# A change to a kernel

A Trainium2 kernel in Tile. Each change is traced through the code before it is run; then its result is given, and at the end why.

## The inputs

From the reference program:

~~~python
D_MODEL = 1024
BATCH = 1
SEQ = 128
DEPTH = 1
DEC_BATCH = 1
DEC_SEQ = 2048
PAST_LEN = 256
GRID_W = 64
D_MIX = D_MODEL
D_REC = D_MIX // 2
D_POOL = D_MIX - D_REC
REC_HEADS = 4
REC_DK = D_REC // REC_HEADS
REC_DV = D_REC // REC_HEADS
CHUNK = 32
POOL_WINDOWS = (2, 4, 8, 16)
POOL_GROUPS = len(POOL_WINDOWS)
POOL_GW = D_POOL // POOL_GROUPS
D_IN = 5 * D_REC + D_POOL
D_FF = -(-8 * D_MODEL // (3 * 256)) * 256
DEEPNORM_ALPHA = (2.0 * DEPTH) ** 0.25
DEEPNORM_BETA = (8.0 * DEPTH) ** -0.25
LN_EPS = 1e-5
RMS_EPS = 1e-6
kernel_name = "hymba_hgrn2_pool_dit_step"
_first_inputs = setup_inputs
_narrow_inputs = setup_inputs
~~~

The reference program's inputs, by name, type and shape:

~~~text
x_prompt: float32 [1, 128, 1024]
x_sample: float32 [1, 2048, 1024]
state_hgrn_fwd: float32 [1, 1, 4, 128, 128]
state_hgrn_bwd: float32 [1, 1, 4, 128, 128]
c: float32 [1, 1024]
c_ctx: float32 [1024]
w_mod: float32 [1, 1024, 6144]
b_mod: float32 [1, 6144]
w_in: float32 [1, 1024, 3072]
lb_fwd_raw: float32 [2, 512]
lb_bwd_raw: float32 [2, 512]
hgrn_norm_g: float32 [1, 128]
pool_w: float32 [1, 4, 128, 128]
pool_scale: float32 [1, 512]
w_out: float32 [1, 1024, 1024]
ln1_g: float32 [1, 1024]
ln1_b: float32 [1, 1024]
w_ffn_gate: float32 [1, 1024, 2816]
w_ffn_up: float32 [1, 1024, 2816]
w_ffn_down: float32 [1, 2816, 1024]
ln2_g: float32 [1, 1024]
ln2_b: float32 [1, 1024]
~~~

## The kernel

This version passes the check below. Parts that the changes do not touch are left out, as marked.

~~~python
from contextlib import ExitStack
import concourse.bass as bass
import concourse.tile as tile
from concourse import mybir
from concourse._compat import with_exitstack
F32 = mybir.dt.float32
F32R = mybir.dt.float32r
I32 = mybir.dt.int32
AF = mybir.ActivationFunctionType
ALU = mybir.AluOpType
PSUM = bass.MemoryType.PSUM
DRAM = bass.MemoryType.DRAM
P = 128
D = 1024
KT = 8
NS = 16
NT = 17
T = NT * P
H = 4
DFF = 2816
NF = DFF // P
ALPHA = 2.0 ** 0.25
LN_EPS = 1e-5
RMS_EPS = 1e-6
POOLW = (2, 4, 8, 16)
GR, GC = 32, 64
WINS = [(0, 3), (3, 3), (6, 3), (9, 3), (12, 3), (15, 2)]
NW = 3 * P
LAG = 1
DP = 400
FK = 4
WB = 6
RB3 = 6
LA = 5
EP = 2
EW = 3
XP = 400
PADD = (1, 1, 1, 1)
PLO = (0, 0, 0, 0, 0, 0, 0)
# ... lines 40 to 43 left out
VB = 6
XB = 1
YB = 2
VG = ((0, 1), (2,))
TL = 6
UQ = lambda nc: nc.scalar
UB = 6
PL = 2
PS = 20
MS = 0
MP = 0
WOP = False
YLP = True
NOWV = 2
EC = (1, 1, 1, 1, 1, 3)
TT = (0, 1, 1, 1, 1, 0)
PO = (0, 0)
HB = 9
RB = {"zk": 6, "sq": 5}
OWIN = [(0, 3), (3, 3), (6, 3), (9, 3), (12, 3), (15, 2)]
SBS = [(0, 384), (768, 384), (1536, 320)]
NP = NF // 2
PCS = [[[(0, b + h * n, n)] for h in range(2)] for b, n in SBS[:2]]
PCS.append([[(0, 1536 + 256 * h, 256), (256, NS * P + 64 * h, 64)] for h in range(2)])
DWIN = [(0, 4), (4, 4), (8, 4), (12, 3), (15, 2)]
def f(ap):
    return ap.bitcast(F32)
@with_exitstack
def body(ctx: ExitStack, tc: tile.TileContext, xT, x, wmT, bmT, cc, w_in, w_v, w_u, lbf, lbb, ng, pw, ps,
# ... lines 73 to 75 left out
    V, A, G, PE, SY = nc.vector, nc.scalar, nc.gpsimd, nc.tensor, nc.sync
    dram = ctx.enter_context(tc.tile_pool(name="dram", bufs=1, space=DRAM))
    sq_d = dram.tile([H, P, T], F32, name="sq_d")
    v_d = dram.tile([T, H * P], F32, name="v_d")
    ob_d = dram.tile([H, P, NT, P], F32, name="ob_d")
    u_d = dram.tile([H, P, T], F32, name="u_d")
    y_d = [dram.tile([KT, P, n * P], F32, name=f"y_d{w}") for w, (_, n) in enumerate(WINS)]
    h2_d = [[dram.tile([KT, P, n], F32, name=f"h2_d{i}{h}") for h in range(2)] for i, (_, n) in enumerate(SBS)]
    t_d = [[dram.tile([4, P, n], F32, name=f"t_d{i}{q}") for q in range(4)] for i, (_, n) in enumerate(SBS)]
    x1_d = dram.tile([T, D], F32, name="x1_d")
    act_d = dram.tile([NF, P, T], F32, name="act_d")
    cp = ctx.enter_context(tc.tile_pool(name="const", bufs=1))
    ident = cp.tile([P, P], F32, name="ident")
    ones = cp.tile([P, P], F32, name="ones")
    V.memset(ones, 1.0)
    mhalf = cp.tile([P, 4], F32, name="mhalf")
    V.memset(mhalf, -0.5)
    mod = cp.tile([P, 2, 48], F32, name="mod")
    bm = cp.tile([P, 48], F32, name="bm")
    def split(hi, lo, src, pool=False, after=None):
        c_ = A.activation(hi, src, AF.Copy)
        if after is not None:
            order(c_, after)
        if pool:
            G.tensor_tensor(lo, src, f(hi), op=ALU.subtract)
        else:
            V.tensor_tensor(lo, src, f(hi), op=ALU.subtract)
    def mm3(out, w, m, start, stop):
        PE.matmul(out, w[0], m[0], start=start, stop=False)
        PE.matmul(out, w[0], m[1], start=False, stop=False)
        PE.matmul(out, w[1], m[0], start=False, stop=stop)
    def gate_row(o_, dgp, pps, i, j0, nm):
        for hh in range(2):
            ps_ = pps(f"gbp{nm}{hh}")
            for j in range(4):
                dg = dgp.tile([P, P], F32, tag="dg", name=f"dg{nm}{hh}{j}", bufs=1)
                c_ = j0 + 4 * hh + j
                V.tensor_scalar(dg, ident, mod[:, i, c_:c_ + 1], None, op0=ALU.mult)
                PE.matmul(ps_[:, j * P:j * P + P], ones, dg, start=True, stop=True)
            A.activation(o_[:, hh * 512:hh * 512 + 512], ps_, AF.Copy)
    R = "tile"
    keep = tc.keep_in_program_order
    def order(later, earlier):
        tc.add_manual_dep(later.ins, earlier.ins.name,
                          mybir.DependencyInfo(mybir.DependencyClass.NoSync, mybir.DependencyReason.DATA),
                          reason="function table order")
    sg = ExitStack()
    wst = sg.enter_context(tc.tile_pool(name="wst", bufs=2, reuse_waits=R))
    sa = ExitStack()
    sw = ExitStack()
    wA = sw.enter_context(tc.tile_pool(name="wA", bufs=16, reuse_waits=R))
    with ExitStack() as sx:
        hp = sx.enter_context(tc.tile_pool(name="hp", bufs=HB, reuse_waits=R))
        xp = sx.enter_context(tc.tile_pool(name="xp", bufs=3, reuse_waits=R))
        sB = ExitStack()
        cbp = sB.enter_context(tc.tile_pool(name="cbp", bufs=1, side="right", reuse_waits=R))
        cbt = [cbp.tile([P, D], F32, name=f"cb{i}") for i in range(2)]
        def cond(i):
            SY.dma_start(cbt[i], cc[i:i + 1, :].broadcast_to([P, D]))
            A.activation(cbt[i], cbt[i], AF.Silu)
        cond(0)
        def modcol(wt, j, i, jk=None):
            if jk is None:
                jk = cbp.tile([P, D], mybir.dt.bfloat16, tag="jkg", name=f"jk{j}_{i}")
            return V.scalar_tensor_tensor(out=jk, in0=wt, scalar=1.0, in1=cbt[i], op0=ALU.mult, op1=ALU.mult,
                                          accum_out=mod[:, i, j:j + 1])
        def modcol_p(wt, j, i):
            G.tensor_tensor(wt, wt, cbt[i], op=ALU.mult)
        def modacc(wt, j):
            return A.activation(wt, wt, AF.Copy, accum_out=mod[:, 1, j:j + 1])
        def modfin(eng, i, j, n, add):
            m_ = mod[:, i, j:j + n]
            eng.tensor_tensor(m_, m_, bm[:, j:j + n], op=ALU.add)
            if add:
                eng.tensor_scalar(m_, m_, add, None, op0=ALU.add)
        def hcalc(hi, lo, xs, k, ci):
            sc = mod[:, ci, 8 + k:9 + k]
            sh = mod[:, ci, k:k + 1]
            A.activation(hi, xs, AF.Identity, scale=sc, bias=sh)
            V.tensor_scalar(xs, xs, sc, sh, op0=ALU.mult, op1=ALU.add)
            hl[0] = V.tensor_tensor(lo, xs, f(hi), op=ALU.subtract)
# ... lines 157 to 159 left out
        def hwin(w, sw):
            t0, n = WINS[w]
            N = n * P
            hs = []
            for k in range(KT):
                xs = xp.tile([P, NW], F32, tag="xs", name=f"xs{sw}_{w}_{k}")
                hlast[0] = SY.dma_start(xs[:, :N], xT[k, :, t0 * P:t0 * P + N])
                hi = hp.tile([P, NW], F32R, tag="hhi", name=f"hhi{sw}_{w}_{k}")
                lo = hp.tile([P, NW], F32R, tag="hlo", name=f"hlo{sw}_{w}_{k}")
# ... lines 169 to 173 left out
        def load_m(m, after=None):
            st = wst.tile([P, KT, P], F32, tag="wst", name=f"st{m}")
            SY.dma_start(st, w_in[m])
            hi = wA.tile([P, KT, P], F32R, tag="wA", name=f"wmh{m}")
            lo = wA.tile([P, KT, P], F32R, tag="wA", name=f"wml{m}")
            split(hi, lo, st, after=after)
            return hi, lo
        with ExitStack() as s0:
            up = s0.enter_context(tc.tile_pool(name="up", bufs=1, reuse_waits=R))
            uh = s0.enter_context(tc.tile_pool(name="uh", bufs=2, reuse_waits=R))
            uacc = s0.enter_context(tc.tile_pool(name="uacc", bufs=8, space=PSUM, reuse_waits=R))
            wu, wmt = [], {}
            def uscale(us, ps_, m, c0, N):
                L = min(N, NS * P - c0)
                i_ = A.activation(us[:, :L], ps_[:, :L], AF.Copy, scale=1.0 / POOLW[m] ** 2)
                if L < N:
                    i_ = A.activation(us[:, L:N], ps_[:, L:N], AF.Copy, scale=1.0 / POOLW[m])
                return i_
            su = ExitStack()
            usp = su.enter_context(tc.tile_pool(name="usp", bufs=4, side="right", reuse_waits=R))
            for bi, segs in enumerate((((0, 512), (512, 512)), ((1024, 512), (1536, 384)))):
                W = sum(n for _, n in segs)
                pss = {}
                for m in range(H):
                    for si, (c0, N) in enumerate(segs):
                        pss[m, si] = uacc.tile([P, 512], F32, tag="ua", name=f"ua{bi}_{m}_{si}")[:, :N]
                for k in range(KT):
                    hi = uh.tile([P, D], F32R, tag="uhi", name=f"uhi{bi}_{k}")[:, :W]
                    lo = uh.tile([P, D], F32R, tag="ulo", name=f"ulo{bi}_{k}")[:, :W]
                    if bi == 0:
                        for j, add in ((k, 0.0), (8 + k, 1.0)):
                            wt = wA.tile([P, D], F32, tag="wA", name=f"wm{j}")
# ... lines 206 to 212 left out
                    if bi == 0:
                        st = wst.tile([P, H * P], F32, tag="wst", name=f"stu{k}")
                        SY.dma_start(st, w_u[k])
                        wuh = up.tile([P, H * P], F32R, name=f"wuh{k}")
                        wul = up.tile([P, H * P], F32R, name=f"wul{k}")
# ... lines 218 to 220 left out
                    xs = uh.tile([P, D], F32, tag="uxs", name=f"uxs{bi}_{k}", bufs=2)[:, :W]
# ... lines 222 to 243 left out
                if bi == 0:
                    us = [usp.tile([P, D], F32, tag="us", name=f"us{bi}_{m}") for m in range(H)]
                    su.close()
                    wB = sB.enter_context(tc.tile_pool(name="wB", bufs=1, side="right", reuse_waits=R))
                else:
                    us = [uh.tile([P, D], F32R if m > 1 else F32, tag=t_, name=f"us{bi}_{m}", bufs=2)[:, :W]
# ... lines 250 to 258 left out
            for k in range(KT):
                st = wst.tile([P, H * P], F32, tag="wst", name=f"stv{k}")
                SY.dma_start(st, w_v[k])
                hi = wB.tile([P, H * P], F32R, name=f"wvh{k}")
                lo = wB.tile([P, H * P], F32R, name=f"wvl{k}")
# ... lines 264 to 267 left out
            uw = [uacc.tile([P, 512], F32, tag="ua", name=f"ua2_{m}") for m in range(2 * H)][H:]
            for m in range(H):
# ... lines 270 to 274 left out
                us = uh.tile([P, 2 * P], F32, tag="us", name=f"us2_{m}")
# ... lines 276 to 281 left out
        for nm, src in (("lbf", lbf), ("lbb", lbb)):
            r = cp.tile([P, 2, H], F32, name=f"{nm}r")
            SY.dma_start(r, src)
            mx = cp.tile([P, H], F32, name=f"{nm}m")
# ... lines 286 to 291 left out
            lb_ = cp.tile([P, H], F32, name=f"{nm}t")
            V.tensor_tensor(lb_, r[:, 0], mx, op=ALU.mult)
            om_ = cp.tile([P, H], F32, name=f"{nm}o")
            V.tensor_scalar(om_, lb_, -1.0, 1.0, op0=ALU.mult, op1=ALU.add)
            nm_ = cp.tile([P, H], F32, name=f"{nm}n")
            V.tensor_scalar(nm_, om_, -1.0, None, op0=ALU.mult)
            small[nm] = (lb_, om_, nm_)
        ngt = cp.tile([P, 1], F32, name="ngt")
        SY.dma_start(ngt, ng)
        SY.dma_start(ident, ident_in)
        acc = sa.enter_context(tc.tile_pool(name="acc", bufs=3, space=PSUM, reuse_waits=R))
        rps = sx.enter_context(tc.tile_pool(name="rps", bufs=1, space=PSUM, reuse_waits=R))
        rp = sx.enter_context(tc.tile_pool(name="rp", bufs=2, reuse_waits=R))
        sft = [rp.tile([P, 3, P], F32, name=f"sf{i}", bufs=1) for i in range(2)]
        seg = rp.tile([P, P], F32, name="seg", bufs=1)
        V.memset(seg, 1.0)
        V.memset(seg[:, ::32], 0.0)
        xbanks = [rps.tile([P, 3, P], F32, name=f"xbank{i}") for i in range(2)]
# ... lines 310 to 312 left out
        mask = rp.tile([P, 3, P], I32, tag="mask", name="mkb", bufs=1)
        SY.dma_start(mask, mkb)
        def gemm_fm(wm_, hs, N, nm):
            ps_ = acc.tile([P, NW], F32, tag="acc", name=f"a{nm}")
            for k in range(KT):
                hi, lo = hs[k]
                mm3(ps_[:, :N], (wm_[0][:, k], wm_[1][:, k]), (hi[:, :N], lo[:, :N]), k == 0, k == KT - 1)
            return ps_[:, :N]
        def gemm_pair(wms, hs, N, nms):
            ps_ = [acc.tile([P, NW], F32, tag="acc", name=f"a{nm}")[:, :N] for nm in nms]
            for k in range(KT):
                hi, lo = hs[k]
                for wm_, p_ in zip(wms, ps_):
                    mm3(p_, (wm_[0][:, k], wm_[1][:, k]), (hi[:, :N], lo[:, :N]), k == 0, k == KT - 1)
            return ps_
        sfi = [0]
        lastexp = [None]
        def rt(tag, nm, N=NW, **kw):
            return rp.tile([P, NW], F32, tag=tag, name=f"{tag}{nm}", **kw)[:, :N]
        def batch(zs, rs, N, cs, u):
            lb_, om_, nm_ = cs
            tab = []
# ... lines 335 to 352 left out
        def rec(hd, w, k_, b_, sq, vt, fwd, u):
            t0, n = WINS[w]
            N = n * P
# ... lines 356 to 360 left out
            L = b4[:, :, :, e]
            pt = rp.tile([P, 3, 11], F32, tag="pt", name=f"pt{u}")[:, :n]
# ... lines 363 to 388 left out
            qs = rp.tile([P, 3, 2, 32], F32, tag="q64", name=f"q64{u}")[:, :n]
            ks = rp.tile([P, 3, 2, 32], F32, tag="k64", name=f"k64{u}")[:, :n]
# ... lines 391 to 398 left out
            def bc(a, j):
                return a.unsqueeze(3).to_broadcast([P, n, j, 32])
            E = G if fwd and PO[1] else V
# ... lines 402 to 406 left out
        def rec_pe(args, S):
# ... lines 408 to 425 left out
            kps = rps.tile([P, 3, P], F32, tag="tr", name=f"kps{u}")
            ksb = rp.tile([P, 3, P], F32, tag="ksb", name=f"ksb{u}", bufs=1)
            ups = rps.tile([P, 3, P], F32, tag="ups", name=f"ups{u}")
            ops = rps.tile([P, 3, P], F32, tag="ops", name=f"ops{u}")
            seq = list(range(n)) if fwd else list(range(n - 1, -1, -1))
            def last(t):
                return (t0 + t) == (NS - 1 if fwd else 0)
# ... lines 433 to 439 left out
            for t in seq:
# ... lines 441 to 447 left out
                if not last(t):
                    sn = rp.tile([P, P], F32, tag=f"S{hd}", name=f"S{u}_{t}")
# ... lines 450 to 457 left out
        def states(src, nm):
            S = {}
            for hd in range(H):
                S[hd] = rp.tile([P, P], F32, tag=f"S{hd}", name=f"S0{nm}{hd}")
                SY.dma_start(S[hd], src[0, 0, hd])
            return S
# ... lines 464 to 466 left out
        def late1(args, heads):
            w, ks_, bs, qs_, vw = args
            t0, n = WINS[w]
            for hd in heads:
                SY.dma_start(sq_d[hd, :, t0 * P:t0 * P + n * P], qs_[hd])
                q1.append(rec(hd, w, ks_[hd], bs[hd], qs_[hd], vw[:, :, hd * P:hd * P + P], False, f"b{w}_{hd}"))
                late1pe(LAG)
        q1 = []
        def late1pe(lag):
            if len(q1) > lag:
                a_ = q1.pop(0)
                hd, w = a_[:2]
                t0, n = WINS[w]
                o_ = rec_pe(a_, S1)
                ob = rp.tile([P, 3, P], F32, tag="ob", name=f"ob{w}_{hd}")
                A.activation(ob[:, :n], o_, AF.Copy)
                SY.dma_start(ob_d[hd, :, t0:t0 + n], ob[:, :n])
        pend = None
        for w in range(len(WINS) - 1, -1, -1):
            t0, n = WINS[w]
            N = n * P
# ... lines 488 to 490 left out
            vw = rp.tile([P, 3, H * P], F32, tag="vw", name=f"vw{w}")
            for grp in VG:
                grp = [t for t in grp if t < n]
                pv = [acc.tile([P, H * P], F32, tag="acc", name=f"av{w}_{t}") for t in grp]
# ... lines 495 to 502 left out
            for hd in range(H):
# ... lines 504 to 515 left out
                for j in now:
                    wt = wst.tile([P, D], F32, tag="wst", name=f"wm{j}")
# ... lines 518 to 535 left out
        gbp = ctx.enter_context(tc.tile_pool(name="gbp", bufs=1, side="right", reuse_waits=R))
        gb00 = gbp.tile([P, D], F32, tag="gb", name="gb00")
        sB = ExitStack()
        rp2 = sx.enter_context(tc.tile_pool(name="rp2", bufs=2, reuse_waits=R))
        pp = sB.enter_context(tc.tile_pool(name="pp", bufs=2, side="right", reuse_waits=R))
        pwt = pp.tile([P, H, P], F32, name="pwt", bufs=1)
        SY.dma_start(pwt, pw)
        pst = pp.tile([P, H], F32, name="pst", bufs=1)
        SY.dma_start(pst, ps)
        edt = pp.tile([P, H, 16], F32, name="edt", bufs=1)
        SY.dma_start(edt, edge.unsqueeze(0).broadcast_to([P, H, 16]))
        lastpow = [None]
        def after(i_):
            if lastpow[0] is not None:
                order(i_, lastpow[0])
        def gadd(a, b):
            after(G.tensor_tensor(a, a, b, op=ALU.add))
        def gmul(a, b):
            after(G.tensor_tensor(a, a, b, op=ALU.mult))
        units = []
        def pool_units(gi):
            w = POOLW[gi]
            h = w // 2
            R_, C = GR + h, GC + h
            st = {}
            def begin():
                st["b"] = pp.tile([P, R_, C], F32, tag="big", name=f"big{gi}", bufs=1)
# ... lines 563 to 565 left out
                line = pp.tile([P, P + 8], F32, tag="line", name=f"line{gi}", bufs=1)[:, :P + h]
# ... lines 567 to 576 left out
            def cols(r0):
                big = st["b"]
                rs = slice(r0, r0 + 8)
                m = 1
                while m < w:
                    gadd(big[:, rs, :C - m], big[:, rs, m:])
                    m *= 2
                gmul(big[:, rs, :h], edt[:, gi, 0:h].unsqueeze(1).to_broadcast([P, 8, h]))
                if h > 1:
                    gmul(big[:, rs, GC - h + 1:GC], edt[:, gi, 8:8 + h - 1].unsqueeze(1).to_broadcast([P, 8, h - 1]))
            def rows(c0):
                big = st["b"]
                cs = slice(c0, c0 + 16)
                m = 1
                while m < w:
                    gadd(big[:, :R_ - m, cs], big[:, m:, cs])
                    m *= 2
                gmul(big[:, :h, cs], edt[:, gi, 0:h].unsqueeze(2).to_broadcast([P, h, 16]))
                if h > 1:
                    gmul(big[:, GR - h + 1:GR, cs], edt[:, gi, 8:8 + h - 1].unsqueeze(2).to_broadcast([P, h - 1, 16]))
            def out(c0):
                N = min(384, T - c0)
                ua = pp.tile([P, 384], F32, tag="ua", name=f"ua{gi}_{c0}", bufs=UB)
                SY.dma_start(ua[:, :N], u_d[gi, :, c0:c0 + N])
                L = min(N, NS * P - c0)
                u3 = ua[:, :L].rearrange("p (r c) -> p r c", c=GC)
                A.activation(ua[:, :L], ua[:, :L], AF.Copy, scale=float(w * w))
                after(G.tensor_tensor(u3, st["b"][:, c0 // GC:c0 // GC + L // GC, :GC], u3, op=ALU.subtract))
                if L < N:
                    A.activation(ua[:, L:N], ua[:, L:N], AF.Copy, scale=float(w))
                    after(G.tensor_tensor(ua[:, L:N], st["l"][:, :P], ua[:, L:N], op=ALU.subtract))
                pq.append((slot[0], gi, c0, N, ua))
# ... lines 609 to 617 left out
        def pool_mm(lag=0):
            while pq and pq[0][0] <= slot[0] - lag:
                _, gi, c0, N, ua = pq.pop(0)
                pp_ = acc.tile([P, 384], F32, tag="acc", name=f"pp{gi}_{c0}")
                PE.matmul(pp_[:, :N], pwt[:, gi], ua[:, :N], start=True, stop=True)
                yo = pp.tile([P, 384], F32, tag="yo", name=f"yo{gi}_{c0}")
                A.activation(yo[:, :N], pp_[:, :N], AF.Copy, scale=pst[:, gi:gi + 1])
                SY.dma_start(y_d[c0 // NW][4 + gi], yo[:, :N])
# ... lines 626 to 630 left out
        def pool_step(final=False):
            pool_mm(0 if final else PL)
            slot[0] += 1
            n_, c_ = 0, 0.0
            while units and (final or (n_ < 3 and c_ < 5.6 and spent[0] < poolT * slot[0] / PS)):
                c, fn, out_ = units.pop(0)
                fn()
                n_ += out_
                spent[0] += c
                c_ += c
        fin2 = []
        def late2b():
            if not fin2:
                return
            w, hd, osb, sg_ = fin2.pop(0)
            t0, n = WINS[w]
            c0 = t0 * P
            yps = rps.tile([P, 3, P], F32, tag="tr", name=f"yps{w}_{hd}")
            for t in range(n):
                PE.transpose(yps[:, t], osb[:, t], ident)
            V.scalar_tensor_tensor(out=sg_, in0=yps[:, :n].rearrange("p a b -> p (a b)"), scalar=ngt[:, 0:1],
                                   in1=sg_, op0=ALU.mult, op1=ALU.mult)
            SY.dma_start(y_d[w][hd], sg_)
        def late2(args, heads):
            w, ks_, bs, gs, vw = args
            t0, n = WINS[w]
            N = n * P
            c0 = t0 * P
            for hd in heads:
                sq = rp2.tile([P, NW], F32, tag="sql", name=f"sql{w}_{hd}")[:, :N]
                SY.dma_start(sq, sq_d[hd, :, c0:c0 + N])
                q2.append((rec(hd, w, ks_[hd], bs[hd], sq, vw[:, :, hd * P:hd * P + P], True, f"f{w}_{hd}"), gs[hd]))
                late2pe(LAG)
        q2 = []
        def late2pe(lag):
            if len(q2) > lag:
# ... lines 667 to 669 left out
                ob = rp.tile([P, 3, P], F32, tag="ob", name=f"ob2{w}_{hd}")
                SY.dma_start(ob[:, :n], ob_d[hd, :, t0:t0 + n])
                o_ = rec_pe(a_, S2)
                osb = rp2.tile([P, 3, P], F32, tag="osb", name=f"osb{w}_{hd}")
                V.tensor_tensor(osb[:, :n], o_, ob[:, :n], op=ALU.add)
                ss = rp2.tile([P, 3], F32, tag="ss", name=f"ss{w}_{hd}")
                for t in range(n):
                    jk = rp2.tile([P, P], F32, tag="sqj", name=f"sqj{w}_{hd}_{t}", bufs=1)
# ... lines 678 to 689 left out
        for w in range(len(WINS)):
            t0, n = WINS[w]
            N = n * P
# ... lines 693 to 696 left out
            vw = rp.tile([P, 3, H * P], F32, tag="vw", name=f"vw2{w}")
            SY.dma_start(vw[:, :n], v_d[c0:c0 + N, :].rearrange("(t p) e -> p t e", p=P))
            if w == 2:
                gate_row(gb00, gbp, lambda nm: acc.tile([P, 512], F32, tag="acc", name=nm), 0, 16, "00")
            if w == 1:
                late1pe(0)
                if not S2:
                    S2.update(states(s0f, "f"))
                    mask = rp.tile([P, 3, P], I32, tag="mask", name="mkf", bufs=1)
                    SY.dma_start(mask, mkf)
                    for i in range(2):
                        sft[i] = rp2.tile([P, 3, P], F32, name=f"sff{i}", bufs=1)
                        V.memset(sft[i], 0.0)
            zs, gs = [], []
            for hd in range(H):
# ... lines 712 to 725 left out
                if w == len(WINS) - 1:
                    for k in (2 * hd, 2 * hd + 1):
                        st = wst.tile([P, D], F32, tag="wst", name=f"wos{k}")
                        SY.dma_start(st, w_out[k])
                        hi = wA.tile([P, D], F32R, tag="wA", name=f"woh{k}")
                        lo = wA.tile([P, D], F32R, tag="wA", name=f"wol{k}")
# ... lines 732 to 738 left out
        tep = ctx.enter_context(tc.tile_pool(name="tep", bufs=1, side="right", reuse_waits=R))
        ys_ = []
        for k in range(KT):
            xs = xp.tile([P, NW], F32, tag="xs", name=f"yxs{k}")
            SY.dma_start(xs, y_d[0][k])
            hi = hp.tile([P, NW], F32R, tag="hhi", name=f"yxh{k}")
            lo = hp.tile([P, NW], F32R, tag="hlo", name=f"yxl{k}")
            split(hi, lo, xs)
            ys_.append((hi, lo))
        y3p = sx.enter_context(tc.tile_pool(name="y3p", bufs=1, reuse_waits=R))
        st = wst.tile([P, KT, P], F32, tag="wst", name="y3st")
        SY.dma_start(st, y_d[1][:, :, 0:P].rearrange("k p t -> p k t"))
        y3h = y3p.tile([P, KT, P], F32R, name="y3h")
        y3l = y3p.tile([P, KT, P], F32R, name="y3l")
# ... lines 753 to 755 left out
        def early(c):
            t, hh = c // 2, c % 2
            if hh == 0 and t < 3:
                tte.append(tep.tile([P, D], F32, tag=f"te{t}", name=f"tte{t}"))
            cs = slice(hh * 512, hh * 512 + 512)
            ps_ = acc.tile([P, 512], F32, tag="acc", name=f"oe{t}_{hh}")
            for k in range(KT):
                yk = (y3h[:, k], y3l[:, k]) if t == 3 else [a[:, t * P:t * P + P] for a in ys_[k]]
                mm3(ps_, yk, (wo[k][0][:, cs], wo[k][1][:, cs]), k == 0, k == KT - 1)
            if t == 3:
                ps3.append(ps_)
                return
            V.tensor_tensor(tte[t][:, cs], ps_, gb00[:, cs], op=ALU.mult)
        ei = 0
        for hd, ne in enumerate(EC):
            late2b()
            if hd < H:
                late2(pend, [hd])
            elif hd == H:
                late2pe(0)
            for _ in range(ne):
                early(ei)
                ei += 1
    def rstd(var, st_pool, nm):
        rs = st_pool.tile([P, 1], F32, tag="rs", name=f"rs{nm}")
        G.tensor_scalar(rs, var, LN_EPS, None, op0=ALU.add)
        G.tensor_tensor(rs, rs, mhalf[:, 0:1], op=ALU.pow)
        return rs
    def stats(t, st_pool, nm):
        st = st_pool.tile([P, 2, 6], F32, tag="st", name=f"st{nm}")
        for hh in range(2):
            V.bn_stats(st[:, hh], t[:, hh * 512:hh * 512 + 512])
        mv = st_pool.tile([P, 2], F32, tag="mv", name=f"mv{nm}")
        V.bn_aggr(mv, st)
        return mv, rstd(mv[:, 1:2], st_pool, nm)
    xo, raw, wop_, chain, out3 = {}, {}, {}, {}, {}
    cq = []
    lastx = [None]
    held = [None]
    def hold(i_):
        if held[0] is not None:
            order(i_, held[0])
    def combos(sb, pool, tag, nb):
        n = SBS[sb][1]
        a_d, b_d = h2_d[sb]
        for kt in range(4):
            t_ = pool.tile([P, 4, NW], F32, tag=tag, name=f"cx{sb}_{kt}", bufs=nb)[:, :, :n]
            a, b, c, d = (t_[:, q] for q in range(4))
            def load(a=a, b=b, c=c, d=d, kt=kt):
                for t, src in ((a, a_d[kt]), (b, b_d[kt]), (d, b_d[kt + 4]), (c, a_d[kt + 4])):
                    hold(SY.dma_start(t, src))
            def calc(a=a, b=b, c=c, d=d):
                G.tensor_tensor(a, b, a, op=ALU.subtract)
                G.tensor_tensor(b, d, b, op=ALU.subtract)
                G.tensor_tensor(d, d, a, op=ALU.subtract)
                G.tensor_tensor(c, c, d, op=ALU.subtract)
            def store(a=a, b=b, c=c, d=d, kt=kt):
                for q, t in ((0, a), (2, b), (1, d), (3, c)):
                    SY.dma_start(t_d[sb][q][kt], t)
            cq.extend((load, calc, store))
            yield
    def xprep(sb, o):
        n = SBS[sb][1]
        src = (h2_d[sb][0][0:4], t_d[sb][0], t_d[sb][1], h2_d[sb][0][4:8], t_d[sb][2], h2_d[sb][1][4:8], t_d[sb][3])[o]
        hl = [[], []]
        tl = []
        if o < 3:
            ts_ = [(x2p if o == 2 else xor).tile([P, 4, NW], F32R, tag="x2" if o == 2 else f"x{c}{o}",
                                                 name=f"x{c}{sb}_{o}", bufs=2 if o == 2 else 1)[:, :, :n] for c in "hl"]
            tl = [[a[:, c:c + 2] for a in ts_] for c in (0, 2)]
        else:
            tl = [[wA.tile([P, 2, NW], F32R, tag="wA", name=f"x{c}{sb}_{o}_{q}")[:, :, :n] for c in "hl"]
                  for q in range(2)]
        for c in range(2):
            st = wst.tile([P, 2, n], F32, tag="wst", name=f"xst{sb}_{o}_{c}")
            lastx[0] = SY.dma_start(st, src[2 * c:2 * c + 2].rearrange("k p t -> p k t"))
            split(tl[c][0], tl[c][1], st)
            for a, b in zip(hl, tl[c]):
                a += [b[:, 0], b[:, 1]]
        xo[sb, o] = hl
    ri = [0]
    def getraw(key):
        if key not in raw:
            sb, j, i, q = key
            if ri[0] < 0:
                tag = ("yhi", "ylo", "yst")[-ri[0] % 3]
                r = yp_.tile([P, KT * P], F32, tag=tag, name=f"raw{sb}_{j}_{i}_{q}", bufs=2)
                ri[0] -= 1
            else:
                r = wst.tile([P, KT * P], F32, tag="wst", name=f"raw{sb}_{j}_{i}_{q}")
            SY.dma_start(r, w_gu[NP * q + j, i].rearrange("p k m -> p (k m)"))
            raw[key] = r
        return raw[key]
    def wprep(sb, j, p, i):
        def add(q, out, a, b, op):
            (G if PADD[q] else V).tensor_tensor(out, a, b, op=op)
        r = [getraw((sb, j, i, q)) for q in range(1 if p == 0 else 2)]
        half = lambda q, h: r[q][:, h * 512:h * 512 + 512]
        key = (sb, j, i)
        if p == 0:
            src = half(0, 0)
        elif p == 1:
            src = chain[key] = gs_.tile([P, 512], F32, tag="sa", name=f"sa{sb}_{j}_{i}", bufs=2)
            add(0, src, half(1, 0), half(1, 1), ALU.add)
        elif p == 2:
            src = chain[key]
            add(1, src, src, half(0, 0), ALU.subtract)
        elif p == 3:
            src = half(0, 1)
        elif p == 4:
            src = gs_.tile([P, 512], F32, tag="s3", name=f"s3{sb}_{j}_{i}", bufs=1)
            add(2, src, half(0, 0), half(1, 0), ALU.subtract)
        elif p == 5:
            src = chain[key]
            add(3, src, half(0, 1), src, ALU.subtract)
        else:
            src = half(1, 1)
        hi = gw.tile([P, 512], F32R, tag="gwh", name=f"gwh{sb}_{j}_{p}_{i}")
        lo = gw.tile([P, 512], F32R, tag="gwl", name=f"gwl{sb}_{j}_{p}_{i}")
        split(hi, lo, src, PLO[p])
        wop_[sb, j, p, i] = (hi, lo)
    def product(sb, j, p, cp_):
        n = SBS[sb][1]
        for i in range(2):
            key = (sb, j, i)
            nm = f"{sb}_{j}_{i}"
            st = out3.setdefault(key, {})
            pool_ = (acc, gacc, gacc, acc, gacc, gacc, acc)[p]
            ps_ = pool_.tile([P, 512], F32, tag="acc" if pool_ is acc else "ga", name=f"g{p}{nm}")[:, :n]
            wh_, wl_ = wop_.pop((sb, j, p, i))
            xh_, xl_ = xo[sb, p]
            for kt in range(4):
                c = slice(kt * P, kt * P + P)
                PE.matmul(ps_, wh_[:, c], xh_[kt], start=kt == 0, stop=False)
                PE.matmul(ps_, wh_[:, c], xl_[kt], start=False, stop=False)
                PE.matmul(ps_, wl_[:, c], xh_[kt], start=False, stop=kt == 3)
            if p < 2:
                st[p] = gs_.tile([P, NW], F32, tag=f"c{p}", name=f"c{p}{nm}", bufs=2)[:, :n]
                A.activation(st[p], ps_, AF.Copy)
                continue
            if p == 2:
                u2 = st[2] = cp_.tile([P, NW], F32, tag="c2", name=f"c2{nm}", bufs=2)[:, :n]
                V.tensor_tensor(u2, ps_, st[0], op=ALU.add)
                w5 = st[3] = cp_.tile([P, NW], F32, tag="c3", name=f"c3{nm}", bufs=2)[:, :n]
                G.tensor_tensor(w5, u2, st[1], op=ALU.add)
                continue
            f_, tok = ((0, 0), (1, 1), (0, 1), (1, 0))[p - 3]
            v = cp_.tile([P, NW], F32, tag="v", name=f"v{p}{nm}", bufs=VB)[:, :n]
            V.tensor_tensor(v, ps_, st[(0, 3, 3, 2)[p - 3]], op=ALU.add)
            if p == 4:
                V.tensor_tensor(st[2], ps_, st[2], op=ALU.add)
            if i == 0:
                g_ = v
                A.activation(g_, v, AF.Silu)
                out3[sb, j, "g", p] = g_
            else:
                g_ = out3.pop((sb, j, "g", p))
                V.tensor_tensor(g_, v, g_, op=ALU.mult)
                for l0, g0, m in PCS[sb][tok]:
                    SY.dma_start(act_d[NP * f_ + j, :, g0:g0 + m], g_[:, l0:l0 + m])
    seq = [(sb, j, p) for sb in range(len(SBS)) for j in range(NP) for p in range(7)]
    ahead = [EW]
    def wahead(q):
        while ahead[0] < min(len(seq), q):
            for i in range(2):
                wprep(*seq[ahead[0]], i)
            ahead[0] += 1
    gw = sg.enter_context(tc.tile_pool(name="gw", bufs=WB, side="right", reuse_waits=R))
    gs_ = sg.enter_context(tc.tile_pool(name="gs", bufs=2, side="right", reuse_waits=R))
    x2p = sg.enter_context(tc.tile_pool(name="x2p", bufs=2, side="right", reuse_waits=R))
    xor = sg.enter_context(tc.tile_pool(name="xor", bufs=1, side="right", reuse_waits=R))
    gacc = sa.enter_context(tc.tile_pool(name="gacc", bufs=5, space=PSUM, reuse_waits=R))
    yp_ = sw.enter_context(tc.tile_pool(name="yp", bufs=YB, reuse_waits=R))
    with ExitStack() as sx:
        op = sx.enter_context(tc.tile_pool(name="op", bufs=4, reuse_waits=R))
        wp = sx.enter_context(tc.tile_pool(name="wop2", bufs=1, reuse_waits=R))
        l1 = wp.tile([P, 2, KT], F32, name="l1")
        SY.dma_start(l1, ln1T)
        ab = wp.tile([P, 2, 2, KT], F32, name="ab")
# ... lines 935 to 941 left out
        def trans(ks_):
            if not tq:
                return
            w, t0, n, xns = tq[0]
            N = n * P
# ... lines 947 to 949 left out
            for k in ks_:
                tp = gacc.tile([P, 512], F32, tag="ga", name=f"tp{w}_{k}")
                ho = op.tile([P, NW], F32, tag="ho", name=f"ho{w}_{k}", bufs=2)
# ... lines 953 to 963 left out
        for w, (t0, n) in enumerate(OWIN):
            N = n * P
            c0 = t0 * P
            xns = []
            if w == 3:
                gb0.append(tep.tile([P, D], F32, tag="te0", name="gb01"))
                gate_row(gb0[1], gbp, lambda nm: acc.tile([P, 512], F32, tag="acc", name=nm), 1, 16, "01")
# ... lines 971 to 976 left out
            for t in range(n):
# ... lines 978 to 980 left out
                tt = tte[t0 + t] if t0 + t < 3 else op.tile([P, D], F32, tag="tt", name=f"tt{w}_{t}", bufs=4)
                if not early_:
                    yst = yp_.tile([P, KT, P], F32, tag="yst", name=f"yst{w}_{t}", bufs=2)
                    o_ = (t0 + t) % 3 * P
                    SY.dma_start(yst, y_d[(t0 + t) // 3][:, :, o_:o_ + P].rearrange("k p t -> p k t"))
                    yhi = yp_.tile([P, KT, P], F32R, tag="yhi", name=f"yhi{w}_{t}")
                    ylo = yp_.tile([P, KT, P], F32R, tag="ylo", name=f"ylo{w}_{t}")
                    split(yhi, ylo, yst)
                if w < 2:
                    xr = x2p.tile([P, 4, NW], F32, tag="x2", name=f"xr{w}_{t}").rearrange("p a b -> p (a b)")[:, :D]
                else:
                    xr = tep.tile([P, D], F32, tag=f"te{1 + xi[0] % 2}", name=f"xr{w}_{t}")
                    xi[0] += 1
                SY.dma_start(xr, x[r0:r0 + P, :])
                for hh in range(2):
                    cs = slice(hh * 512, hh * 512 + 512)
                    if t0 + t == 3:
                        V.tensor_tensor(tt[:, cs], ps3[hh], gb00[:, cs], op=ALU.mult)
                    elif not early_:
                        if hh == 0:
                            ps_ = acc.tile([P, 512], F32, tag="acc", name=f"oa{w}_{t}_{hh}")
                        else:
                            ps_ = gacc.tile([P, 512], F32, tag="ga", name=f"oa{w}_{t}_{hh}")
                        for k in range(KT):
                            mm3(ps_, (yhi[:, k], ylo[:, k]),
                                (wo[k][0][:, cs], wo[k][1][:, cs]), k == 0, k == KT - 1)
                        V.tensor_tensor(tt[:, cs], ps_, gb0[ci][:, cs], op=ALU.mult)
                    if t == TT[w]:
                        trans(range(4 * hh, 4 * hh + 4))
# ... lines 1010 to 1015 left out
            if w == 1:
                cgen = combos(0, x2p, "x2", 2)
            if w > 1:
                for _ in range(3 if w < 4 else 0):
                    next(cgen, None)
                    while cq:
                        cq.pop(0)()
# ... lines 1023 to 1031 left out
    with ExitStack() as sx:
        ap_ = sx.enter_context(tc.tile_pool(name="gact", bufs=2, reuse_waits=R))
        cgen = None
        for q, (sb, j, p) in enumerate(seq):
            if q < EP:
                continue
            wahead(q + 1 + LA)
            product(sb, j, p, ap_)
            if j == NP - 1 and sb + 1 < len(SBS):
                xprep(sb + 1, p)
            if sb == 0 and p == 0 and j in (2, 5):
                cgen = combos(1 if j == 2 else 2, ap_, "cx", 1)
            if cgen is not None and p % 2 == 0:
                if not cq:
                    next(cgen, None)
                if cq:
                    cq.pop(0)()
            if sb == 1 and j == 2 and p == 0:
                gb1 = [gbp.tile([P, D], F32, tag="gb", name="gb10"), tep.tile([P, D], F32, tag="te0", name="gb11")]
                for i in range(2):
                    gate_row(gb1[i], gbp, lambda nm: acc.tile([P, 512], F32, tag="acc", name=nm), i, 40, f"1{i}")
                lr = []
                for i in range(2):
                    r = tep.tile([P, D], F32, tag=f"te{1 + i}", name=f"l2r{i}")
                    hold(SY.dma_start(r, ln2r[i:i + 1, :].broadcast_to([P, D])))
                    lr.append(r)
    sa.close()
    sw.close()
    sg.close()
    with ExitStack() as sx:
        wh = sx.enter_context(tc.tile_pool(name="dwh", bufs=3, reuse_waits=R))
        ap_ = sx.enter_context(tc.tile_pool(name="dact", bufs=4, reuse_waits=R))
        wp = sx.enter_context(tc.tile_pool(name="dw", bufs=1, reuse_waits=R))
        op = sx.enter_context(tc.tile_pool(name="dop", bufs=2, reuse_waits=R))
        acc = sx.enter_context(tc.tile_pool(name="dacc", bufs=8, space=PSUM, reuse_waits=R))
        wd = {}
        def gain(xr):
            G.tensor_tensor(xr, xr, gbr[0], op=ALU.mult)
            G.tensor_tensor(xr, xr, gbr[1], op=ALU.add)
        def finish_a(w, t, tt, xr):
            keep(V.tensor_tensor(tt, tt, xr, op=ALU.add))
            mv, rs = stats(tt, op, f"2_{w}_{t}")
            half.append((w, t, tt, mv, rs))
        def finish_b():
            w, t, tt, mv, rs = half.pop(0)
            t0, n = DWIN[w]
            r0 = (t0 + t) * P
            dst = yp[0] if t0 + t == NS else ys[0, r0:r0 + P, :]
            keep(V.tensor_scalar(tt, tt, mv[:, 0:1], rs, op0=ALU.subtract, op1=ALU.mult))
            G.tensor_tensor(tt, tt, lr[0], op=ALU.mult)
            G.tensor_tensor(tt, tt, lr[1], op=ALU.add)
            SY.dma_start(dst, tt)
        def finish_now(w, t, tt, xr, pss_, g_):
# ... lines 1085 to 1087 left out
            st = op.tile([P, 2, 6], F32, tag="st", name=f"st2_{w}_{t}")
# ... lines 1089 to 1093 left out
            mv = op.tile([P, 2], F32, tag="mv", name=f"mv2_{w}_{t}")
# ... lines 1095 to 1108 left out
        todo, half = [], []
        for w, (t0, n) in enumerate(DWIN):
            N = n * P
            c0 = t0 * P
            pss = [[acc.tile([P, 512], F32, tag="da", name=f"da{w}_{t}_{hh}") for hh in range(2)] for t in range(n)]
# ... lines 1114 to 1116 left out
            for kk, grp in enumerate(groups):
                ops = []
                for k in grp:
                    hpri = tc.high_priority(offset=DP if w == 0 and k < 3 else 0)
                    hpri.__enter__()
                    if w == 0:
                        wd[k] = wp.tile([P, D], F32, tag=f"wd{k}", name=f"wd{k}")
                        SY.dma_start(wd[k], w_dn[k])
                    q = k - (NF - tail) if final else -1
                    if q >= 0:
                        whi, wlo = (wp.tile([P, D], F32R, tag=f"wd{2 * q + i}", name=f"wt{i}_{k}") for i in range(2))
                    else:
                        whi = wh.tile([P, D], F32R, tag="whi", name=f"whi{w}_{k}")
                        wlo = wh.tile([P, D], F32R, tag="wlo", name=f"wlo{w}_{k}")
                    split(whi, wlo, wd[k])
                    st = ap_.tile([P, 512], F32, tag="as", name=f"as{w}_{k}")[:, :N]
                    SY.dma_start(st, act_d[k, :, c0:c0 + N])
                    if q >= 0:
                        if q % 2 == 0:
                            at4 = wp.tile([P, 4, 2 * P], F32R, tag=f"wd{2 * tail + q // 2}", name=f"at4_{k}")
                        ahi, alo = at4[:, q % 2 * 2], at4[:, q % 2 * 2 + 1]
                    else:
                        ahi = ap_.tile([P, 512], F32R, tag="ahi", name=f"ahi{w}_{k}")[:, :N]
                        alo = ap_.tile([P, 512], F32R, tag="alo", name=f"alo{w}_{k}")[:, :N]
# ... lines 1141 to 1157 left out
            if w == 0:
                gbr = []
                for i in range(2):
                    r = wp.tile([P, D], F32, name=f"l1r{i}")
# ... lines 1162 to 1164 left out
            for t in range(n):
                ci = 1 if t0 + t == NS else 0
                r0 = (t0 + t) * P
                xr = op.tile([P, D], F32, tag="xr2", name=f"xr2{w}_{t}", bufs=4)
                SY.dma_start(xr, x1_d[r0:r0 + P, :])
                tt = op.tile([P, D], F32, tag="tt2", name=f"tt2{w}_{t}", bufs=5)
# ... lines 1171 to 1222 left out
_OUTS = [((1, 128, 1024), 'float32'), ((1, 2048, 1024), 'float32'),
         ((1, 1, 4, 128, 128), 'float32'), ((1, 1, 4, 128, 128), 'float32')]
def kernel(**inputs):
# ... lines 1226 to 1232 left out
    for name, a in _layout(inputs).items():
        a = _np.ascontiguousarray(a)
        arrays[f"in_{name}_dram"] = a
        args.append(nc.dram_tensor(f"in_{name}_dram", a.shape, _mybir.dt.from_np(a.dtype), kind="ExternalInput").ap())
    for i, (shape, dtype) in enumerate(_OUTS):
        dt = _mybir.dt.from_np(_np.dtype(dtype))
        args.append(nc.dram_tensor(f"out_{i}_dram", shape, dt, kind="ExternalOutput").ap())
# ... lines 1240 to 1244 left out
~~~

## The check

Each version is built for the chip and then run in the instruction-level simulator with its race detector on. The run must end, and the outputs must be finite and agree with the reference within bounds. A version can fail by a data race, a semaphore race, a deadlock, NaN or inf, wrong values, a read of memory that it has not written, or a refusal by the build. The simulator fills memory that was never written with NaN and refuses most reads of bytes that still belong to an earlier tile. Tile gives a tile its slot at its first write; tiles of one tag take their slots in the order in which the code first writes them, while other ready work may be reordered; a deadlock over slots is found when the kernel is built.

## Change 1, to the kernel above

~~~diff
--- before.py
+++ after.py
@@ -795,28 +795,33 @@
     def hold(i_):
         if held[0] is not None:
             order(i_, held[0])
-    def combos(sb, pool, tag, nb):
-        n = SBS[sb][1]
+    def combos(sb, pool, tag, nb, parts=1):
+        m = SBS[sb][1] // parts
         a_d, b_d = h2_d[sb]
-        for kt in range(4):
-            t_ = pool.tile([P, 4, NW], F32, tag=tag, name=f"cx{sb}_{kt}", bufs=nb)[:, :, :n]
-            a, b, c, d = (t_[:, q] for q in range(4))
-            def load(a=a, b=b, c=c, d=d, kt=kt):
+        for kt, h in ((k, h) for k in range(4) for h in range(parts)):
+            cs = slice(h * m, h * m + m)
+            if parts > 1:
+                t_ = pool.tile([P, D], F32, tag=tag, name=f"cx{sb}_{kt}_{h}")
+                a, b, c, d = (t_[:, q * m:q * m + m] for q in range(4))
+            else:
+                t_ = pool.tile([P, 4, NW], F32, tag=tag, name=f"cx{sb}_{kt}", bufs=nb)
+                a, b, c, d = (t_[:, q, :m] for q in range(4))
+            def load(a=a, b=b, c=c, d=d, kt=kt, cs=cs):
                 for t, src in ((a, a_d[kt]), (b, b_d[kt]), (d, b_d[kt + 4]), (c, a_d[kt + 4])):
-                    hold(SY.dma_start(t, src))
+                    hold(SY.dma_start(t, src[:, cs]))
             def calc(a=a, b=b, c=c, d=d):
                 G.tensor_tensor(a, b, a, op=ALU.subtract)
                 G.tensor_tensor(b, d, b, op=ALU.subtract)
                 G.tensor_tensor(d, d, a, op=ALU.subtract)
                 G.tensor_tensor(c, c, d, op=ALU.subtract)
-            def store(a=a, b=b, c=c, d=d, kt=kt):
+            def store(a=a, b=b, c=c, d=d, kt=kt, cs=cs):
                 for q, t in ((0, a), (2, b), (1, d), (3, c)):
-                    SY.dma_start(t_d[sb][q][kt], t)
+                    SY.dma_start(t_d[sb][q][kt][:, cs], t)
             cq.extend((load, calc, store))
             yield
     def xprep(sb, o):
         n = SBS[sb][1]
-        src = (h2_d[sb][0][0:4], t_d[sb][0], t_d[sb][1], h2_d[sb][0][4:8], t_d[sb][2], h2_d[sb][1][4:8], t_d[sb][3])[o]
+        src = (h2_d[sb][0][0:4], t_d[sb][0], h2_d[sb][0][4:8], t_d[sb][1], t_d[sb][2], h2_d[sb][1][4:8], t_d[sb][3])[o]
         hl = [[], []]
         tl = []
         if o < 3:
@@ -858,10 +863,10 @@
             src = chain[key] = gs_.tile([P, 512], F32, tag="sa", name=f"sa{sb}_{j}_{i}", bufs=2)
             add(0, src, half(1, 0), half(1, 1), ALU.add)
         elif p == 2:
+            src = half(0, 1)
+        elif p == 3:
             src = chain[key]
             add(1, src, src, half(0, 0), ALU.subtract)
-        elif p == 3:
-            src = half(0, 1)
         elif p == 4:
             src = gs_.tile([P, 512], F32, tag="s3", name=f"s3{sb}_{j}_{i}", bufs=1)
             add(2, src, half(0, 0), half(1, 0), ALU.subtract)
@@ -893,17 +898,16 @@
                 st[p] = gs_.tile([P, NW], F32, tag=f"c{p}", name=f"c{p}{nm}", bufs=2)[:, :n]
                 A.activation(st[p], ps_, AF.Copy)
                 continue
-            if p == 2:
-                u2 = st[2] = cp_.tile([P, NW], F32, tag="c2", name=f"c2{nm}", bufs=2)[:, :n]
-                V.tensor_tensor(u2, ps_, st[0], op=ALU.add)
-                w5 = st[3] = cp_.tile([P, NW], F32, tag="c3", name=f"c3{nm}", bufs=2)[:, :n]
-                G.tensor_tensor(w5, u2, st[1], op=ALU.add)
+            c0, c1 = st[0], st[1]
+            if p == 3:
+                V.tensor_tensor(c0, ps_, c0, op=ALU.add)
+                G.tensor_tensor(c1, c0, c1, op=ALU.add)
                 continue
-            f_, tok = ((0, 0), (1, 1), (0, 1), (1, 0))[p - 3]
+            f_, tok = {2: (0, 0), 4: (1, 1), 5: (0, 1), 6: (1, 0)}[p]
             v = cp_.tile([P, NW], F32, tag="v", name=f"v{p}{nm}", bufs=VB)[:, :n]
-            V.tensor_tensor(v, ps_, st[(0, 3, 3, 2)[p - 3]], op=ALU.add)
+            V.tensor_tensor(v, ps_, c1 if p in (4, 5) else c0, op=ALU.add)
             if p == 4:
-                V.tensor_tensor(st[2], ps_, st[2], op=ALU.add)
+                V.tensor_tensor(c0, ps_, c0, op=ALU.add)
             if i == 0:
                 g_ = v
                 A.activation(g_, v, AF.Silu)
@@ -1039,8 +1043,8 @@
             product(sb, j, p, ap_)
             if j == NP - 1 and sb + 1 < len(SBS):
                 xprep(sb + 1, p)
-            if sb == 0 and p == 0 and j in (2, 5):
-                cgen = combos(1 if j == 2 else 2, ap_, "cx", 1)
+            if sb == 0 and p == 0 and j in (1, 6):
+                cgen = combos(1 if j == 2 else 2, wst, "wst", 2, 2)
             if cgen is not None and p % 2 == 0:
                 if not cq:
                     next(cgen, None)
~~~

### Trace

1. The diff, hunk by hunk.
- `combos`: new argument `parts`; width `m = SBS[sb][1] // parts`; loop over `(kt, h)`; for `parts > 1` a `[P, D]` tile from `pool` with `tag`, cut into four slices of `m`; loads from `h2_d[sb]` and stores to `t_d[sb]` take columns `cs`.
- `xprep`: sources for `o == 2` and `o == 3` swap (`h2_d[sb][0][4:8]` and `t_d[sb][1]`); tags `x2`, `wA`, `wst`.
- `wprep`: branches `p == 2` and `p == 3` swap; tags `sa`, `gwh`, `gwl`, `wst`.
- `product`: tiles `c2` and `c3` go; `c0`, `c1` are updated in place at `p == 3`; `f_, tok` becomes a dictionary; PSUM tags `acc` and `ga` keep their order.
- Main loop: trigger `j in (1, 6)`, call `combos(1 if j == 2 else 2, wst, "wst", 2, 2)`.

2. `combos` with `parts=1`, still called as `combos(0, x2p, "x2", 2)`. Here `m = 384`, `cs = slice(0, 384)`, and `t_[:, q, :m]` names the same bytes as before. This call is unchanged in effect.

3. `combos` with `parts=2`. For sb 2, `m = 320 // 2 = 160`; the slices are 0:160, 160:320, 320:480, 480:640 of 1024 columns; `cs` is 0:160 or 160:320 of a 320-wide `h2_d` and `t_d` row. Everything is in bounds. The tile is 4096 bytes per partition, equal to `[P, D]` tiles such as `wos{k}` already in tag `wst`, so the pool does not grow. `G.tensor_tensor` has only SBUF operands. The closures bind `cs=cs`, so each load and store keeps its own half.

4. Do the swapped products still pair? Write Mold(p) for the old product p. New `p == 2` uses weight `half(0, 1)` and input `h2_d[sb][0][4:8]`, which is Mold(3). New `p == 3` uses `chain - half(0, 0)` with `t_d[sb][1]`, which is Mold(2). The chain order is p=1 create, p=3 subtract, p=5 reverse subtract, the same sequence of updates as before; p=2 and p=4 do not touch `chain[key]`. Both pairings hold.

5. The sums in `product`, by hand:
- p=2: `v = Mold(3) + c0`, with `c0` still M0, to `(0, 0)`. Old p=3 gave `ps_ + st[0]` to `(0, 0)`.
- p=3: `c0 = Mold(2) + M0` (old `u2`), then `c1 = c0 + M1` (old `w5`).
- p=4: `v = M4 + c1` to `(1, 1)`, then `c0 += M4` (old `st[2]` update).
- p=5: `v = M5 + c1` to `(0, 1)`.
- p=6: `v = M6 + c0` to `(1, 0)`.
All four outputs match the old algebra. The read of `c0` at p=2 and its overwrite at p=3 are accesses to one tile, which Tile orders, as is the GpSimd read of `c0` at p=3 against the VectorE write at p=4. Each VectorE add has one PSUM input, the most the Trainium skill's page "PSUM — Partial Sum Buffer" allows, and the GpSimd add reads `c0` and `c1` in SBUF only.

6. Slots of `c0` and `c1` (`bufs=2`, one per `i`). They now live until p=6 and p=5 of the same j. The next first writes are at p=0 and p=1 of j+1, later in program order than all those reads, so no reader depends on the waiting writer. With `q < EP` skipped, p=0 and p=1 of the first j are made earlier and return at `if p < 2`; `cp_` is first needed at p=2, where it is `ap_`.

7. Which sb does the new trigger build? The condition admits j=1 and j=6. The argument is still `1 if j == 2 else 2`. At j=1 the test `j == 2` is false, giving 2. At j=6 it is false again, giving 2. `combos(1, ...)` is therefore never called in this loop. The only other printed call is `combos(0, x2p, "x2", 2)`. In the passing version `t_d[1]` was written by the j=2 call, through `store` alone among the printed lines.

8. Step count for the generators. Steps fall at p = 0, 2, 4, 6, four per j. Each generator needs 8 units × 3 = 24 steps. The first runs over j=1..5, 20 steps: 6 full units, then load and calc of unit 7 (kt=3, h=0), leaving its `store` in `cq`. At j=6 `cgen` is replaced; the first step pops that leftover store; unit 8 (kt=3, h=1) of the first generator is never made. The second has 19 steps left in sb 0 (j=6..10) and 5 more in sb 1 (j=0 and p=0 of j=1), so all 24 finish, long before `xprep(2, ...)` at sb 1, j=10. `t_d[2]` ends fully written, mostly twice with equal values, from the read-only `h2_d[2]`.

9. First read of `t_d[1]`. At sb 0, `j == NP - 1 = 10`, `xprep(sb + 1, p)` runs with sb 1. For p=0 the source is `h2_d[1][0][0:4]`, whose writer is not changed. For p=1 the source is `t_d[1][0]`: `SY.dma_start(st, src[2 * c:2 * c + 2].rearrange(...))` reads rows 0:2 and then 2:4 of a DRAM tile that nothing has written. The same follows at p=3 (`t_d[1][1]`), p=4 (`t_d[1][2]`) and p=6 (`t_d[1][3]`). The bytes go through `split` into `xo[1, 1]`, then into matmuls, `act_d` columns 1152:1536 and the output `ys`. This is a read of unwritten memory on every schedule.

10. Does tag `wst` (`bufs=2`) deadlock now that a `cx` tile shares it with `raw` and `xst` tiles? With `LA = 5`, trip q issues `wprep` for q+5. At p=2 of j, `wprep` p=0 of j+1 loads raw (i=0, q=0) and (i=1, q=0); at p=3, `wprep` p=1 needs (i=0, q=1) while raw (0, 0) is still read up to `wprep` p=4. That is four live raw tiles, more than two `wst` slots, which disagrees with a passing kernel if all came from `wst`.

11. Resolving step 10. `getraw` has the branch `if ri[0] < 0`, which rotates raw tiles over `yhi`, `ylo`, `yst` in `yp_` (two slots each, six in all) and only decrements `ri`. `yp_` is held by `sw`, open through this loop. The count fits only on that branch; the line that makes `ri` negative is not printed, and neither are lines 1023 to 1031. On that branch `wst` carries only `cx` and `xst` tiles in this loop.

12. `cx` against `xst` at sb 0, j=10. After the leftover store, the second generator's step s (from 1) is load, calc, store in turn; j=10 holds steps 16 to 19: load of unit 6 at p=0, calc at p=2, store at p=4, load of unit 7 at p=6. While one `cx` tile holds a slot, `xprep` writes two `xst` tiles per trip. If the free slot is reused, each `xst` is released by its `split` and the sequence proceeds. If slots rotate strictly, the second `xst` at p=1 waits for the `cx` tile, whose store comes later on the same SP queue; its calc and store depend only on its own load, so they are ready work that may be reordered ahead. The next `cx` first write follows the `xst` writes in code order and adds no cycle. A deadlock is not shown by the printed lines, though the margin is thin.

13. Weighing. The algebra, bounds and engine rules close in steps 2 to 6. A build-time deadlock on `wst` would be met first but is only possible. The read of `t_d[1][0]` at `xprep(1, 1)` is certain. It comes as a DMA out of never-written DRAM, so it is either reported as such or copied as NaN fill and caught at the following `split` or in the outputs; a builder check on a tile read without a writer is a lesser possibility. The fault itself is the unwritten read, and the forecast is a failure on that read, with NaN the close second.

Verdict before the run: it reads memory that it has not written, or goes out of bounds (chance of passing: 2 in 100).

### Result

The version produced NaN or inf.

~~~text
NonfiniteError: t_d10_77 has 98304 nan elements, 100%
~~~

## Trying a fix

Steps 7 and 9 found it: `t_d10` is `t_d[1][0]`, and 98304 = 2 × 128 × 384 is the `2 * c` read at c=0. The selector still tests `j == 2`. Step 8's missing eighth unit also needs six j, hence 7 for 6.

~~~diff
--- before.py
+++ after.py
@@ -1044,6 +1044,6 @@
             if j == NP - 1 and sb + 1 < len(SBS):
                 xprep(sb + 1, p)
-            if sb == 0 and p == 0 and j in (1, 6):
-                cgen = combos(1 if j == 2 else 2, wst, "wst", 2, 2)
+            if sb == 0 and p == 0 and j in (1, 7):
+                cgen = combos(1 if j == 1 else 2, wst, "wst", 2, 2)
             if cgen is not None and p % 2 == 0:
                 if not cq:
~~~

The 24 steps of sb 1 now fill j=1..6, before `xprep(1, 1)` at j=10. Those of sb 2 take 16 in j=7..10 and 8 in j=0..1 of sb 1, before `xprep(2, 1)`. At j=10 the step phase is load, calc, store, load, as in the version that built, so a new deadlock over `wst` is unlikely. The main risk is an error in values that the NaN hid. Chance of passing: 90 in 100.

The patched version passed the check.

The run confirms that the trigger pair and selector together cure the fault; it was not run on a chip. Neither line was tested alone: that 6 would be too early rests on the count of 24 steps at four per j. No order is added, and the split halves and swapped products stay. The second trigger comes one j later, and the first now builds sb 1.

## Why change 1 failed

The rule comes from the code: the bytes that a load takes from a scratch tile need a writer that is built, and run to its end, before that load. Before the change `j in (2, 5)` agreed with `j == 2`, and each generator's 12 steps fitted its three j, so none was replaced early.

A chip would be harmed too: the code feeds those DRAM bytes, whatever they hold, into the matmuls for tokens 768:1536 (not run).

The trace in hindsight. Step 13 ranked the report of an unwritten read first and NaN "the close second"; the message reports NaN, at the DRAM load itself rather than at "the following `split` or in the outputs". Step 8's counts hold (20, 19 + 5). Step 10 is wrong in one detail: raw (0, 0) is read up to `wprep` p=5, by `add(3, src, half(0, 1), src, ALU.subtract)`, not p=4; the count of four live raw tiles stands. Step 11 rested on left-out lines for `ri`. The deadlock doubt of steps 10 to 12 is settled: the failing version built and ran, and the patched version also puts `cx` tiles in `wst`. Its pass also supports the algebra of steps 4 and 5. The loss of the eighth unit in step 8 does not occur in the patched version, which replaces `cgen` at j=7, after the 24 steps of j=1..6.

To carry over. When the trigger values of a loop change, evaluate every expression that tests the same index at each new value, count whether the work started at one value ends before the next, then list the writer of each DRAM scratch tile (here `t_d[sb]` for every sb) before its first load.
